# A change to a kernel

A Trainium2 kernel in raw Bass. Each change is traced through the code before it is run; then its result is given, and at the end why.

## The inputs

From the reference program:

~~~python
D_MODEL = 1024
BATCH = 1
SEQ = 128
DEPTH = 1
DEC_BATCH = 1
DEC_SEQ = 2048
PAST_LEN = 256
GRID_W = 64
MIX_WIDTH = D_MODEL
POOL_WINDOWS = (2, 4, 8, 16)
POOL_WIDTH = MIX_WIDTH // 4
POOL_GROUP = POOL_WIDTH // len(POOL_WINDOWS)
ATTN_WIDTH = MIX_WIDTH - POOL_WIDTH
N_HEADS = 6
HEAD_DIM = ATTN_WIDTH // (2 * N_HEADS)
V_DIM = 2 * HEAD_DIM
IN_WIDTH = POOL_WIDTH + 3 * ATTN_WIDTH
N_EXPERTS = 16
CAPACITY_FACTOR = 2
D_EXPERT = D_MODEL
ROPE_BASE = 10000.0
EPS = 1e-6
Q_BLOCK = 128
kernel_name = "hybrid_pool_diffattn_ec_moe_diffusion_step"
_drawn_inputs = setup_inputs
def setup_inputs(seed: int = 0) -> dict:
    key = jax.random.key(seed)
    ks = jax.random.split(key, 32)
    f32 = jnp.float32
    nrm = lambda k, shape, s: jax.random.normal(k, shape, f32) * s
    D = D_MODEL
    return {
        "x_prompt": nrm(ks[0], (BATCH, SEQ, D), 1.0),
        "x_sample": nrm(ks[1], (DEC_BATCH, DEC_SEQ, D), 1.0),
        "cache_k": nrm(ks[2], (DEC_BATCH, DEPTH, PAST_LEN, N_HEADS, 2, HEAD_DIM), 1.0),
        "cache_v": nrm(ks[3], (DEC_BATCH, DEPTH, PAST_LEN, N_HEADS, V_DIM), 1.0),
        "c": nrm(ks[4], (DEC_BATCH, D), 1.0),
        "c_ctx": nrm(ks[5], (D,), 1.0),
        "norm1_g": 1.0 + nrm(ks[6], (DEPTH, D), 0.02),
        "norm2_g": 1.0 + nrm(ks[7], (DEPTH, D), 0.02),
        "w_ada": nrm(ks[8], (DEPTH, D, 6 * D), 0.5 * D ** -0.5),
        "b_ada": nrm(ks[9], (DEPTH, 6 * D), 0.02),
        "w_in": nrm(ks[10], (DEPTH, D, IN_WIDTH), D ** -0.5),
        "q_norm_g": 1.0 + nrm(ks[11], (DEPTH, HEAD_DIM), 0.02),
        "k_norm_g": 1.0 + nrm(ks[12], (DEPTH, HEAD_DIM), 0.02),
        "lambda_q1": nrm(ks[13], (DEPTH, HEAD_DIM), 0.1),
        "lambda_k1": nrm(ks[14], (DEPTH, HEAD_DIM), 0.1),
        "lambda_q2": nrm(ks[15], (DEPTH, HEAD_DIM), 0.1),
        "lambda_k2": nrm(ks[16], (DEPTH, HEAD_DIM), 0.1),
        "subln_g": 1.0 + nrm(ks[17], (DEPTH, V_DIM), 0.02),
        "w_pool": nrm(ks[18], (DEPTH, len(POOL_WINDOWS), POOL_GROUP, POOL_GROUP), POOL_GROUP ** -0.5),
        "pool_scale": 1.0 + nrm(ks[19], (DEPTH, POOL_WIDTH), 0.1),
        "w_out": nrm(ks[20], (DEPTH, MIX_WIDTH, D), MIX_WIDTH ** -0.5),
        "w_router": nrm(ks[21], (DEPTH, D, N_EXPERTS), D ** -0.5),
        "w_gate": nrm(ks[22], (DEPTH, N_EXPERTS, D, D_EXPERT), D ** -0.5),
        "w_up": nrm(ks[23], (DEPTH, N_EXPERTS, D, D_EXPERT), D ** -0.5),
        "w_down": nrm(ks[24], (DEPTH, N_EXPERTS, D_EXPERT, D), D_EXPERT ** -0.5),
    }
def setup_inputs(seed=0):
    import zlib
    import numpy as np
    out = dict(_drawn_inputs(seed))
    spreads = {}
    factors = {'cache_k': 6.348,
     'cache_v': 5.296,
     'norm1_g': 2.875,
     'norm2_g': 8.0,
     'q_norm_g': 8.0,
     'k_norm_g': 3.16,
     'lambda_q1': 8.0,
     'lambda_k1': 8.0,
     'lambda_q2': 8.0,
     'lambda_k2': 8.0,
     'subln_g': 8.0,
     'pool_scale': 4.328}
    for name, (base, spread) in spreads.items():
        noise = np.random.default_rng([zlib.crc32(name.encode()), seed]).standard_normal(out[name].shape)
        drawn = base * np.exp(spread * noise) if base else spread * noise
        out[name] = __import__('jax').numpy.asarray(drawn.astype(out[name].dtype))
    for name, factor in factors.items():
        out[name] = (out[name] * factor).astype(out[name].dtype)
    return out
~~~

## The kernel

This version passes the check below. Parts that the changes do not touch are left out, as marked.

~~~python
from contextlib import ExitStack
import numpy as np
import concourse.bass as bass
from concourse import mybir
F32 = mybir.dt.float32
F32R = mybir.dt.float32r
BF16 = mybir.dt.bfloat16
U32 = mybir.dt.uint32
ALU = mybir.AluOpType
ACT = mybir.ActivationFunctionType
AX = mybir.AxisListType.X
P = 128
D = 1024
KD = D // P
T = 2048
TP = 128
NS = T // P
NT = NS + 1
PAST = 256
NPAST = PAST // P
H = 6
HD = 64
POOL = 256
WINDOWS = (2, 4, 8, 16)
KEYS = PAST + T
# ... lines 26 to 32 left out
PAD = 8
# ... lines 34 to 40 left out
def clear_spent(pool, sems):
    for s in sems:
        pool.sem_clear(s)
class Bag:
    pass
class Slot:
    def __init__(self, h, i, j=None, odd=0, first=None):
        self.h, self.j, self.odd, self.first = h, j, odd, first
        self.i = i if j is None else first + 2 * j + odd
        ref = i if j is None else first + odd
        self.par = parity(h, ref)
        self.prev_par = 1 - self.par if ref or h >= 2 else 0
        self.zero = j is None and i == 0
        self.front, self.back, self.qkv, self.kq = kinds(h, ref)
# ... lines 55 to 73 left out
class Event:
    def __init__(self, sem, per, par=None, sync=None):
        self.sem, self.par, self.sync = sem, par, sync
        self.per, self.start, total = {}, {}, 0
        for step in all_steps():
# ... lines 79 to 90 left out
    def wait(self, eng, s, k=0):
        value = self.before(s) + k
        if isinstance(value, int):
            if value > 0:
                eng.wait_ge(self.sem, value)
        else:
            assert self.start[(s.h, s.first + s.odd)] + k > 0
            eng.wait_ge(self.sem, value)
# ... lines 99 to 106 stand in the diff
    with eng.Fori(0, (NS - 1 - first) // 2) as j:
# ... lines 108 to 111 left out
def stage_heads(nc, g, io, outs, held):
    GROUPS = ((0, 1024), (1024, KEYS))
    LAST_GROUPS = ((0, 1024), (1024, 2048), (2048, KEYS))
    BLOCKS = KEYS // P
    TGROUPS = [[0, 1]] + [list(range(b, b + 4)) for b in range(2, BLOCKS, 4)]
    W3 = 3 * P
    JOBS, LATE, SPAN = NS + 2, NS - 2, 2 * P + 2 * PAD
    sems = []
# ... lines 120 to 127 stand in the diff
            return sems[-1]
# ... lines 129 to 148 stand in the diff
        rot = sb("rot", [P, 4, HD])
        parts = sb("parts", [P, 4, 2, HD])
# ... lines 151 to 155 left out
        qTp_lent = lent("qTp_lent", 8 * P)
        qTp = sb("qTp", [P, 2, 4 * P], F32R)
# ... lines 158 to 163 stand in the diff
        cat = sb("cat_h", [P, 2, 2, P], F32R)
# ... lines 165 to 191 left out
        inv_w = sb("inv_w", [P, 2])
# ... lines 193 to 199 stand in the diff
        slabs = [x.rearrange("p (k n) -> p k n", k=KD) for x in (e_lent[:, 0:4096], e_lent[:, 4096:8192], kT_lent[:, 0:4096], hT_lent)]
        LP = T + 2 * PAD
# ... lines 202 to 204 left out
        xt = kT_lent[:, 4608:8704].rearrange("p (r d) -> p r d", r=4)
# ... lines 206 to 212 stand in the diff
        g1row = qT_lent
        gains = qTp_lent[:, 0:4 * HD].rearrange("p (u v c) -> p u v c", u=2, v=2)
        w_blk = ep
        p_tok = kTp_lent.rearrange("p (a n) -> p a n", a=2)
        picker = vp
# ... lines 218 to 223 stand in the diff
        slab2 = w_lent[:, 0:4096].rearrange("p (r k n) -> p r k n", r=2, k=KD)
        mod2 = w_lent[:, 4096:4096 + 1024]
        bias2 = w_lent[:, 5120:5120 + 1024]
        ps_s = ctx.enter_context(nc.psum_tensor("ps_s", [P, 5 * 512], F32))
# ... lines 228 to 233 stand in the diff
            return {"sample": 2 * len(LAST_GROUPS if h == H else GROUPS), "prompt": 2, None: 0}[front]
# ... lines 235 to 240 left out
        s_ready = event("s_ready", on_groups)
# ... lines 242 to 244 left out
        exp_done = event("exp_done", on_groups)
# ... lines 246 to 248 left out
        aT_ready, pv_part = event("aT_ready", on_back(5, 1)), event("pv_part", on_back(5, 1))
        aT_act = event("aT_act", lambda h, i, front, back, qkv, kq: {"sample": 5 if h == H else 4, "prompt": 1, None: 0}[back])
        aT_dve = event("aT_dve", lambda h, i, front, back, qkv, kq: 1 if back == "sample" and h < H else 0)
        o_done, o_sq_done, oms_done, orr_done, on_done, oT_ready, o_hi, o_lo = (
            event(n, on_back(1, 1)) for n in ("o_done", "o_sq_done", "oms_done", "orr_done", "on_done", "oT_ready", "o_hi", "o_lo"))
        cat_saved = [event(f"cat_saved{q}", on_back(16, 16), q) for q in range(2)]
        qkv_ready, qk_copied, v_copied = (event(n, on_qkv(1)) for n in ("qkv_ready", "qk_copied", "v_copied"))
# ... lines 256 to 262 left out
        slab_in = [sem(f"slab_in{q}") for q in range(4)]
# ... lines 264 to 270 stand in the diff
        hT_saved = [sem(f"hT_saved{q}") for q in range(2)]
# ... lines 272 to 278 left out
        pool_saved = [sem(f"pool_saved{q}") for q in range(2)]
        LATE_SAVED = 16 * (LATE // 2 + NS - LATE)
        ms_done, r4_done = event("ms4_done", on_kq(1)), event("r4_done", on_kq(1))
        sq_done = event("sq_done", on_kq(4))
        qkn_done, cos_done, rot_done, lo_done = (event(n, on_kq(1)) for n in ("qkn_done", "cos_done", "rot_done", "qk_lo"))
# ... lines 284 to 288 left out
        w_in, w_hi, w_lo = sem("w_in_h"), sem("w_hi"), sem("w_lo")
# ... lines 290 to 292 left out
        spent, g.spent = g.spent, sems
# ... lines 294 to 298 left out
        def pieces(s):
# ... lines 300 to 305 stand in the diff
            return ps_s[:, KEYS + P:KEYS + P + 64] if late(s) else ps_m[:, 0:64]
# ... lines 307 to 325 left out
        def _(sp):
# ... lines 327 to 417 left out
            with nc.allow_non_contiguous_dma(reason="1024 small constants"):
                sp.dma_start(c_raw[:, 0, :], io["c"].rearrange("b (k p) -> p (b k)", p=P)).then_inc(c_in, 16)
                sp.dma_start(c_raw[:, 1, :], io["c_ctx"].rearrange("(k p) -> p k", p=P)).then_inc(c_in, 16)
            for n in range(4):
                load_slab(n)
            sp.wait_ge(blk_zero, 2)
# ... lines 424 to 430 stand in the diff
            for n, name in enumerate(("lambda_q1", "lambda_k1", "lambda_q2", "lambda_k2")):
                sp.dma_start(parts[:, n, 0, :], io[name][0].partition_broadcast(P)).then_inc(lam_loaded, 16)
# ... lines 433 to 477 left out
            def load_first_halves(s):
# ... lines 479 to 481 left out
                bias = io["b_ada"][0, 2 * D:MODS].rearrange("(i j c) -> j i c", j=4, c=64)
                for j in range(4):
# ... lines 484 to 489 stand in the diff
                if s.h == 1 and s.zero:
# ... lines 491 to 524 left out
                if t.qkv and not t.zero:
                    cos_done.wait(sp, s, 1 if s.kq else 0)
                    sin_done.wait(sp, s, 2 if s.kq else 0)
# ... lines 528 to 533 stand in the diff
                run_steps(sp, h, body)
            sp.wait_ge(mod2_done.sem, NS + 1)
            rows = g.mod[:, 2 * D:MODS].rearrange("b (i j c) -> j b i c", j=4, c=64)
# ... lines 537 to 548 left out
        def dve_copies(s):
            return 1 if s.back == "sample" and s.h < H else 0
# ... lines 551 to 555 left out
        def _(pe):
# ... lines 557 to 625 left out
            def weighted(s, n):
                head = s.h - 1 if s.back == "sample" else s.h - 2
                blocks = TGROUPS[n] if s.back == "sample" else [0]
                if n == 4 and dve_copies(s):
                    aT_dve.wait(pe, s, 1)
                else:
                    aT_act.wait(pe, s, n + 1)
                if n == 0:
                    qk_copied.wait(pe, s)
# ... lines 635 to 654 stand in the diff
# ... lines 655 to 735 left out
            def project_pool(t):
                pe.wait_ge(x_hi, 2 * (t + 1))
                pe.wait_ge(x_lo, 2 * (t + 1))
# ... lines 739 to 746 stand in the diff
# ... lines 747 to 805 left out
            def late_body(s):
# ... lines 807 to 824 left out
                if late(p):
# ... lines 826 to 840 stand in the diff
# ... lines 841 to 890 left out
        def _(act):
# ... lines 892 to 899 left out
            def exps(s, c, some=slice(None)):
# ... lines 901 to 903 left out
                for n, (lo, hi) in list(enumerate(groups_of(s)))[some]:
# ... lines 905 to 912 left out
                    nc.scalar.activation(out, src, ACT.Exp, bias=negm[:, s.par, c:c + 1], scale=HD ** -0.5,
                                         accum_out=acc).then_inc(exp_done.sem, 1)
# ... lines 915 to 922 stand in the diff
                nc.scalar.activation(ms4[:], sq4[:], ACT.Copy, bias=EPS, scale=1.0 / HD).then_inc(ms_done.sem, 1)
# ... lines 924 to 1043 left out
            def late_body(s):
# ... lines 1045 to 1052 left out
                exps(s, 1, slice(0, 2))
# ... lines 1054 to 1059 stand in the diff
                square_out(s)
# ... lines 1061 to 1101 left out
            nc.scalar.activation(scT32[:, :, 0:2], cT[:], ACT.Silu).then_inc(c_silu, 1)
# ... lines 1103 to 1110 stand in the diff
            high_rows(0)
# ... lines 1112 to 1121 left out
        def _(pool):
# ... lines 1123 to 1164 left out
            def body(s):
                if s.h == H - 1 and s.j is None and s.i == 2:
                    qkv_ready.wait(pool, s)
                    nc.gpsimd.memset(w_lent[:, 4096:6144], 0.0).then_inc(blk_zero, 1)
                if s.h == H - 1 and s.j is None and s.i == NS - 1:
                    pool.wait_ge(past_ready, H)
                    nc.gpsimd.memset(scT_wide, 0.0).then_inc(blk_zero, 1)
                if s.kq:
                    rsqrt_kq(s)
                    rotate(s)
                if s.back:
# ... lines 1176 to 1181 stand in the diff
            nc.gpsimd.memset(g.ident[:], 0.0).then_inc(g.consts, 1)
# ... lines 1183 to 1200 left out
        def _(dve):
# ... lines 1202 to 1245 left out
            def negate(s, c):
# ... lines 1247 to 1254 left out
                else:
                    ins = nc.vector.tensor_scalar(out, mx[:, c, 2:3], mxc[:, c:c + 1], -HD ** -0.5, ALU.max, ALU.mult)
# ... lines 1257 to 1264 stand in the diff
                sin_done.wait(dve, s)
# ... lines 1266 to 1552 left out
            for n in range(4):
                mod_rows(n)
                if n >= 2:
# ... lines 1556 to 1558 left out
                    nc.vector.tensor_tensor(g1row[:, half], mod[:, 512 * n:512 * n + 512], g1row[:, half],
# ... lines 1560 to 1567 stand in the diff
# ... lines 1568 to 1589 left out
def stage_output(nc, g, io, outs, held):
    LOOP_FROM, LOOP_PAIRS = 3, 6
    sems = []
    with ExitStack() as ctx:
        def sb(name, shape, dt=F32):
            return ctx.enter_context(nc.sbuf_tensor(name, shape, dt))
# ... lines 1596 to 1609 stand in the diff
# ... lines 1610 to 1617 left out
# ... lines 1618 to 1624 stand in the diff
# ... lines 1625 to 1628 left out
        lmax_done, nmax_done, lexp_done, lrec_done, aff_done = (
            sem(n) for n in ("lmax_done", "nmax_done", "lexp_done", "lrec_done", "aff_done"))
        passed = sem("o_sync_passed")
        def run_tiles(eng, body):
            for t in range(LOOP_FROM):
                body(t, t % 2, 0, t // 2)
# ... lines 1635 to 1640 left out
        spent, g.spent = g.spent, sems
        block = ctx.enter_context(nc.Block())
        @block.sync
        def _(sp):
            def hold(sem_, value):
                wait_positive(sp, sem_, value)
                if not isinstance(value, int):
                    sp.sem_inc(passed, 1)
            def tile_of(t):
# ... lines 1650 to 1656 stand in the diff
                src = io["x_prompt"][0] if prompt else io["x_sample"][0].rearrange("(t p) d -> t p d", p=P)[
# ... lines 1658 to 1667 left out
            def body(t, par, prompt, before):
                if not isinstance(t, int):
                    load_cat(t + 1, 1 - par)
                    load_x(t + 1, 1 - par, 0)
                elif 0 < t < NT - 1:
                    load_cat(t + 1, 1 - par)
                    load_x(t + 1, 1 - par, int(t + 1 == NS))
                if isinstance(t, int) and t == 1:
                    for n in range(3):
                        load_row(1, n, gate_in)
                store(t, par, prompt, before)
# ... lines 1679 to 1691 stand in the diff
# ... lines 1692 to 1698 left out
        def _(pe):
            def turn(t, par):
                wait_positive(pe, h2_done, t + 1)
                wait_positive(pe, h2T_done, 2 * t)
                for half in range(2):
                    for k in range(4 * half, 4 * half + 4):
                        mm = nc.tensor.transpose(ps_t[:, half, (k % 4) * P:(k % 4) * P + P], h2[:, par, k * P:k * P + P],
                                                 g.ident[:])
                    mm.then_inc(h2T_ready, 1)
# ... lines 1708 to 1717 left out
# ... lines 1718 to 1731 stand in the diff
                mm.then_inc(y_ready, 1)
                if not (isinstance(t, int) and t == 0):
                    logits(t - 1, 1 - par)
            run_tiles(pe, body)
            turn(NT - 1, 0)
# ... lines 1737 to 1746 stand in the diff
# ... lines 1747 to 1759 left out
            def body(t, par, prompt, before):
# ... lines 1761 to 1765 left out
                wait_positive(dve, y_ready, t + 1)
                for half in range(2):
                    sl = slice(512 * half, 512 * half + 512)
                    nc.vector.tensor_tensor(x1[:, par, sl], ps_y[:, par, half, :], rows[:, prompt, 0, sl],
                                            ALU.mult).then_inc(gated, 1)
                wait_positive(dve, x_in[par], 16 * before + 16)
                wait_positive(dve, gated, 2 * t + 2)
                nc.vector.tensor_tensor(x1[:, par, :], x1[:, par, :], xt[:, par, :], ALU.add).then_inc(x1_done, 1)
# ... lines 1774 to 1786 left out
                nc.vector.tensor_tensor(h2[:, par, :], h2[:, par, :], rows[:, prompt, 1, :], ALU.add).then_inc(h2_done, 1)
            run_tiles(dve, body)
# ... lines 1789 to 1797 stand in the diff
# ... lines 1798 to 1804 left out
            def body(t, par, prompt, before):
                if not (isinstance(t, int) and t == 0):
                    copies(t - 1)
                    exponentials(t - 1)
                wait_positive(act, x1_done, t + 1)
                wait_positive(act, ss_done, t)
                wait_positive(act, ms_done, t)
                nc.scalar.activation(junk[:], x1[:, par, :], ACT.Square, accum_out=ss[:, par:par + 1]).then_inc(ss_done, 1)
# ... lines 1813 to 1816 left out
        def _(pool):
            def body(t, par, prompt, before):
                wait_positive(pool, ms_done, t + 1)
                wait_positive(pool, scaled, t - 1)
                nc.gpsimd.tensor_tensor(rinv[:, par:par + 1], ms[:, par:par + 1], g.nhalf[:, 0:1],
# ... lines 1822 to 1828 stand in the diff
    g.h2p = ctx.enter_context(nc.sbuf_tensor("h2_prompt", [P, D], F32))
    g.gate2 = ctx.enter_context(nc.sbuf_tensor("gate2", [P, 2, D], F32))
    g.raw_in = [ctx.enter_context(nc.semaphore(f"raw_in{q}")) for q in range(RAW)]
    g.w_hi, g.w_lo, g.h2p_in, g.gate2_in = (
        ctx.enter_context(nc.semaphore(n)) for n in ("e_whi", "e_wlo", "h2p_in", "gate2_in"))
# ... lines 1834 to 1837 left out
def stage_select(nc, g, io, held):
    ROUNDS, STEPS, SIGNED, LIFT = 10, 8, 1024, 2.0 ** 100
    sems = []
    with ExitStack() as ctx:
        def sb(name, shape, dt=F32):
            return ctx.enter_context(nc.sbuf_tensor(name, shape, dt))
        def sem(name):
            sems.append(held.enter_context(nc.semaphore(name)))
            return sems[-1]
# ... lines 1847 to 1878 left out
        spread, turned, turned_s, turned_p, made_lanes = (sem(n) for n in ("spread", "sel_turned", "sel_act", "sel_dve", "made_lanes"))
        tried, judged, found_digit, th_ready, counted = (sem(n) for n in ("tried", "judged", "found_digit", "th_ready", "counted"))
        odd_made, bound_made, lift_done, tallied, halved = (
            sem(n) for n in ("odd_made", "bound_made", "lift_done", "tallied", "halved"))
        step, ranks, iotas, low_part = sem("sel_step"), sem("ranks"), sem("iotas"), sem("low_part")
        RATIO = CAP // CAPP
        spent, g.spent = g.spent, sems
# ... lines 1886 to 1897 left out
        def _(dve):
# ... lines 1899 to 1921 left out
            for n in range(2):
                dve.wait_ge(turned_s, n + 1)
                nc.vector.tensor_scalar(odd[:, 512 * n:512 * n + 512].bitcast(U32), affT[:, 512 * n:512 * n + 512].bitcast(U32),
                                        1, None, ALU.bitwise_or).then_inc(odd_made, 1)
            dve.wait_ge(turned, 4)
# ... lines 1927 to 1933 stand in the diff
# ... lines 1934 to 1953 left out
                if shared:
                    nc.vector.scalar_tensor_tensor(bound[:], digit[:], offset[:, 1:2], cand[:], ALU.bitwise_or,
                                                   ALU.bitwise_or).then_inc(bound_made, 1)
# ... lines 1957 to 1965 stand in the diff
            wide_done = made[0]
# ... lines 1967 to 2001 left out
        def _(pool):
# ... lines 2003 to 2007 left out
# ... lines 2008 to 2024 stand in the diff
# ... lines 2025 to 2027 left out
# ... lines 2028 to 2033 stand in the diff
                act.wait_ge(turned, n + 1)
                src = ps_w[:, n, :] if n < 4 else ps_rp[:, 0:P]
                nc.scalar.copy(affT[:, 512 * n:min(512 * n + 512, NT * P)], src).then_inc(turned_s, 1)
            for r in range(ROUNDS - 1):
# ... lines 2038 to 2045 left out
                if s < EARLY:
# ... lines 2047 to 2049 left out
                    sl = slice(1024 * second, 1024 * second + 1024)
# ... lines 2051 to 2058 left out
            def turn(n):
                pe.wait_ge(spread, n // 2 + 1 if n < 4 else 2)
                for t in range(4 * n, min(4 * n + 4, NT)):
                    at = (t % 4) * P
                    mm = nc.tensor.transpose(ps_w[:, n, at:at + P] if n < 4 else ps_rp[:, 0:P],
                                             wide[:, t].rearrange("p k e -> p (k e)"), g.ident[:])
                mm.then_inc(turned, 1)
# ... lines 2066 to 2088 left out
def stage_experts(nc, g, io, outs):
# ... lines 2090 to 2092 left out
    with ExitStack() as ctx:
        def sb(name, shape, dt=F32):
            return ctx.enter_context(nc.sbuf_tensor(name, shape, dt))
        def sem(name):
            sems.append(ctx.enter_context(nc.semaphore(name)))
            return sems[-1]
        raw, w, h2p, gate2 = g.raw, g.ew, g.h2p, g.gate2
# ... lines 2100 to 2121 left out
        raw_in, w_hi, w_lo, h2p_in, gate2_in = g.raw_in, g.w_hi, g.w_lo, g.h2p_in, g.gate2_in
# ... lines 2123 to 2151 left out
            def body(e, before, more):
                for s in range(0 if before else RAW, SLABS):
                    if not before and s == RAW:
                        sp.wait_ge(gathered, 32)
                    n = SLABS * e + s
                    wait_positive(sp, w_lo, n - RAW + 1)
                    if not isinstance(e, int):
                        sp.sem_inc(passed, 1)
                    sp.dma_start(raw[:, s % RAW, :].rearrange("p (k n) -> p k n", n=256), slab_source(io, e, s)
                                 ).then_inc(raw_in[s % RAW], 16)
# ... lines 2162 to 2189 left out
            def body(e, before, more):
                if more:
                    gather(e + 1)
                scatter(e, more)
# ... lines 2194 to 2218 left out
            def turn(e, p):
                if p == 0:
                    wait_positive(pe, gathered, 32 * e + 32)
                    wait_positive(pe, found_done, 2 * e + 2)
                bank = turned_at(e, p)
                wait_positive(pe, xT_lo, 0 if isinstance(e, int) and e == 0 else PAIRS * e + p)
                for m in range(2):
                    at = (2 * p + m) * P
                    for n in range(2):
                        mm = nc.tensor.transpose(bank[:, m, n * P:n * P + P], xg[:, n, at:at + P], g.ident[:])
                mm.then_inc(xT_ready, 1)
# ... lines 2230 to 2464 left out
def build(nc, io, outs, stop=None):
    g = Bag()
    g.mod = nc.dram_tensor("mod_d", (2, MODS), F32).ap()
    g.hT = nc.dram_tensor("hT_d", (NT, P, 2 * KD * P), F32).ap()
    g.cat = nc.dram_tensor("cat_d", (NT, P, KD, 2, P), F32).ap()
# ... lines 2470 to 2472 left out
        def sb(name, shape, dt=F32):
            return ctx.enter_context(nc.sbuf_tensor(name, shape, dt))
# ... lines 2475 to 2477 left out
        g.spent = []
# ... lines 2479 to 2485 left out
        g.vals = sb("vals", [P, NT, NE, 5], BF16)
# ... lines 2487 to 2496 left out
    half = HD // 2
# ... lines 2498 to 2509 left out
    for w, width in enumerate(WINDOWS):
        rows = slice(64 * (w % 2), 64 * (w % 2) + 64)
# ... lines 2512 to 2529 left out
    io = {name: nc.dram_tensor(name, a.shape, F32, kind="ExternalInput").ap() for name, a in arrays.items()}
# ... lines 2531 to 2534 left out
~~~

## The check

Each version is built for the chip and then run in the instruction-level simulator with its race detector on. The run must end, and the outputs must be finite and agree with the reference within bounds. A version can fail by a data race, a semaphore race, a deadlock, NaN or inf, wrong values, a read of memory that it has not written, or a refusal by the build. The simulator fills memory that was never written with NaN and refuses most reads of bytes that still belong to an earlier tile.

## Change 1, to the kernel above

~~~diff
--- before.py
+++ after.py
@@ -99,8 +99,15 @@
             if self.sync and eng is self.sync[0]:
                 eng.sem_inc(self.sync[1], 1)
 PIECES_FROM, PIECES = 3, 12
+SPLIT_FROM, LOWS, KS_AHEAD = 4, 4, 4
+def aligned(address):
+    return -(-address // 32) * 32
 PIECE = KD * 3 * P // PIECES
 def run_steps(eng, h, body):
+    if h == H:
+        for i in range(NT):
+            body(Slot(h, i))
+        return
     first = PIECES_FROM + (2 if h <= 1 else 0)
     for i in range(first):
         body(Slot(h, i))
@@ -120,8 +127,8 @@
     with ExitStack() as ctx:
         def sb(name, shape, dt=F32):
             return ctx.enter_context(nc.sbuf_tensor(name, shape, dt))
-        def lent(name, width):
-            with nc.sbuf_tensor(name, [P, width], F32) as x:
+        def lent(name, width, dt=F32):
+            with nc.sbuf_tensor(name, [P, width], dt) as x:
                 return x[:]
         def sem(name):
             sems.append(held.enter_context(nc.semaphore(name)))
@@ -129,20 +136,26 @@
         sync_passed = sem("sync_passed")
         def event(name, per, par=None):
             return Event(sem(name), per, par, (nc.sync, sync_passed))
+        g.home = {"kT": aligned(nc.sbuf_base)}
         kT_lent = lent("kT_lent", 4 * KEYS)
         kT = sb("kT", [P, 2, 2, KEYS], F32R)
         kTp_lent = lent("kTp_lent", 4 * P)
         kTp = sb("kTp", [P, 2, 2, P], F32R)
+        g.home["v"] = aligned(nc.sbuf_base)
+        v_rounded = lent("v_rounded", 2 * BLOCKS * P, F32R)
         v = sb("v", [P, 2, BLOCKS, P])
         vp = sb("vp", [P, 2, P])
+        g.home["w_raw"] = aligned(nc.sbuf_base)
+        w_raw_rounded = lent("w_raw_rounded", KD * W3, F32R)
         w_raw = sb("w_raw", [P, KD, 3, P])
+        g.home["w"] = aligned(nc.sbuf_base)
         w_lent = lent("w_lent", 4 * KD * W3)
         w = sb("w", [P, 2, 2, KD, W3], F32R)
+        g.home["hT"] = aligned(nc.sbuf_base)
         hT_lent = lent("hT_lent", 4 * KD * P)
         hT = sb("hT", [P, 2, 2, KD, P], F32R)
         tab = sb("tab", [P, 2, 2, 4, HD])
         qk = sb("qk", [P, 4, HD])
-        qk2 = sb("qk2", [P, 4, HD])
         qkn = sb("qkn", [P, 4, HD])
         cosp = sb("cosp", [P, 4, HD])
         sinp = sb("sinp", [P, 4, HD])
@@ -158,6 +171,7 @@
         e = sb("e", [P, 2, 2, KEYS])
         ep = sb("ep", [P, 2, P])
         aT = sb("aT", [P, 2, 4 * P])
+        aT_fifth = sb("aT_fifth", [P, 4 * P])
         o = sb("o", [P, P])
         o_sq = sb("o_sq", [P, P])
         on = sb("on", [P, P])
@@ -193,7 +207,6 @@
         edge = sb("edge", [P, 2, 2, PAD])
         pscale = sb("pscale", [P, 2])
         pTp = sb("pTp", [P, 2, TP + 2 * PAD])
-        sums_prompt = sb("sums_prompt", [P, 2, TP + 2 * PAD])
         pooled_prompt = sb("pooled_prompt", [P, 2, P])
         e_lent = e[:].rearrange("p a b k -> p (a b k)")
         other = W3 * KD * 2
@@ -206,7 +219,7 @@
         wp = w[:].rearrange("p a l k n -> p (a l k n)")[:, other:other + 4096].rearrange("p (l k n) -> p l k n", l=2, k=KD)
         mod = w_lent[:, other + 4096:other + 6144]
         scT32 = cosp[:].rearrange("p j d -> p (j d)").rearrange("p (k c) -> p k c", k=KD)
-        quarter = qk2[:, 0, 0:32]
+        quarter = sinp[:, 0, 0:32]
         rows_p = w_lent[:, other + 4096:other + 6144].rearrange("p (v d) -> p v d", v=2)
         rows_s = v[:].rearrange("p a b c -> p (a b c)")[:, BLOCKS * P:BLOCKS * P + 2 * D].rearrange("p (v d) -> p v d", v=2)
         wp_raw = v[:].rearrange("p a b c -> p (a b c)")[:, NPAST * P:NPAST * P + KD * POOL].rearrange("p (k n) -> p k n", k=KD)
@@ -218,6 +231,7 @@
         cat_early = aT[:].rearrange("p a n -> p (a n)").rearrange("p (q t l n) -> p q t l n", q=2, t=2, l=2)
         late_at = kT_lent[:, 2 * KEYS:4 * KEYS]
         pooled_early = e_lent[:, 0:512].rearrange("p (q n) -> p q n", q=2)
+        sums_prompt = aT_fifth[:, 0:2 * (TP + 2 * PAD)].rearrange("p (s n) -> p s n", s=2)
         sums_early = e_lent[:, 512:512 + 2 * SPAN].rearrange("p (s n) -> p s n", s=2)
         sums_late = late_at[:, 3072:3072 + 2 * SPAN].rearrange("p (s n) -> p s n", s=2)
         scT_wide = past_parts[:].rearrange("p t c l d -> p (t c l d)")[:, 0:256].rearrange("p (k c) -> p k c", k=KD)
@@ -228,6 +242,25 @@
         ps_t = ctx.enter_context(nc.psum_tensor("ps_t", [P, 2, 512], F32))
         ps_m = ctx.enter_context(nc.psum_tensor("ps_m", [P, 512], F32))
         qT_dram = nc.dram_tensor("qT_d", (2, NS, P, 2 * P), F32).ap()
+        def wo_slice(n):
+            if n < 6:
+                return w[:].rearrange("p a l k n -> p (a l k n)")[:, other + D * n:other + D * n + D]
+            if n < 10:
+                return hT[:].rearrange("p a l k c -> p (a l k c)")[:, D * (n - 6):D * (n - 6) + D]
+            if n < 13:
+                return w_raw_rounded[:, D * (n - 10):D * (n - 10) + D]
+            at = 2 * KEYS - 3 * D + D * (n - 13)
+            return kT[:].rearrange("p h c n -> p (h c n)")[:, at:at + D]
+        def raw_slice(n):
+            if n < 10:
+                return hT_lent[:, D * (n - 6):D * (n - 6) + D]
+            if n < 13:
+                return w_raw[:].rearrange("p k c n -> p (k c n)")[:, D * (n - 10):D * (n - 10) + D]
+            at = 2 * KEYS - 3 * D + D * (n - 13)
+            return kT_lent[:, at:at + D]
+        g.wo = [[wo_slice(KD * b + k) for k in range(KD)] for b in range(2)]
+        wo_raw = [raw_slice(KD + k) for k in range(KD)]
+        g.cat_first = v_rounded[:, 0:KD * 2 * P].rearrange("p (k l n) -> p k l n", k=KD, l=2)
         def on_front(n_s, n_p):
             return lambda h, i, front, back, qkv, kq: {"sample": n_s, "prompt": n_p, None: 0}[front]
         def on_groups(h, i, front, back, qkv, kq):
@@ -264,7 +297,7 @@
         ada_done, mod_done, a_row, picked = (sem(n) for n in ("ada_done", "mod_done", "a_row", "picked"))
         rows_ready, rows_copied, pads_zero = sem("rows_ready"), sem("rows_copied"), sem("pads_zero")
         rows_p_ready, rows_p_copied = sem("rows_p_ready"), sem("rows_p_copied")
-        wp_in, wp_hi, wp_lo = sem("wp_in"), sem("wp_hi"), sem("wp_lo")
+        side_in, side_hi, side_lo = sem("side_in"), sem("side_hi"), sem("side_lo")
         x_in = [sem(f"x_in{q}") for q in range(4)]
         ss_done, msx_done, rinv_done, xs_done = (sem(n) for n in ("ss_done", "msx_done", "rinv_done", "xs_done"))
         xT_ready, x_hi, x_lo = sem("xT_ready"), sem("x_hi"), sem("x_lo")
@@ -300,6 +333,8 @@
             return (s.j is not None or PIECES_FROM <= s.i < NS - 1) and 1 <= s.h < H - 1
         def piece_of(s):
             return s.i - PIECES_FROM
+        def split_of(s):
+            return s.i - SPLIT_FROM if s.h == H and SPLIT_FROM <= s.i < SPLIT_FROM + KD else None
         def out_at(s):
             return ps_s[:, KEYS:KEYS + P] if late(s) else ps_t[:, 0, 2 * P:3 * P]
         def mod_at(s):
@@ -424,7 +459,7 @@
             sp.dma_start(mod[0:2], io["b_ada"][0, 0:2 * D].partition_broadcast(2)).then_inc(b_in, 16)
             load_x(0)
             sp.dma_start(g1row, io["norm1_g"][0].partition_broadcast(P)).then_inc(g1_in, 16)
-            sp.dma_start(wp_raw, io["w_in"][0].rearrange("(k p) n -> p k n", p=P)[:, :, 0:POOL]).then_inc(wp_in, 16)
+            sp.dma_start(wp_raw, io["w_in"][0].rearrange("(k p) n -> p k n", p=P)[:, :, 0:POOL]).then_inc(side_in, 16)
             load_x(1)
             load_weights(0)
             load_x(2)
@@ -484,6 +519,21 @@
                     for b in range(2):
                         dst = bias2[32 * j + b:32 * j + b + 1].rearrange("p (i c) -> p i c", c=64)
                         sp.dma_start(dst, bias[j:j + 1]).then_inc(mod2_in, 16)
+            def load_out(s):
+                qkv_ready.wait(sp, s)
+                s_ready.wait(sp, s)
+                for k in range(KD):
+                    sp.dma_start(wo_raw[k], io["w_out"][0, k * P:k * P + P, :]).then_inc(side_in, 16)
+            def load_first_rows(s):
+                first = Slot(H, 1)
+                sp.wait_ge(side_in, 16 + 16 * KD)
+                cat_saved[first.par].wait(sp, first, 16)
+                cat_saved[1 - first.par].wait(sp, first)
+                sp.wait_ge(pool_saved[0], LATE_SAVED)
+                sp.wait_ge(pool_saved[1], 16 * (LATE // 2))
+                pv_part.wait(sp, s)
+                sp.dma_start(g.cat_first.bitcast(F32).rearrange("p k l n -> p (k l n)"),
+                             g.cat[0].rearrange("p k l c -> p (k l c)")).then_inc(side_in, 16)
             def body(s):
                 if s.zero and s.h < H:
                     load_past(s.h)
@@ -528,6 +578,10 @@
                     load_tab(t)
                 if s.h == H - 1 and s.j is None and s.i == 2:
                     load_first_halves(s)
+                if s.h == H and s.i == 2:
+                    load_out(s)
+                if s.h == H and s.i == NS - 1:
+                    load_first_rows(s)
             for t in range(NT):
                 first_pass(Slot(0, t))
             for h in range(1, H + 1):
@@ -635,20 +689,23 @@
                     v_copied.wait(pe, s)
                     mod2_done.wait(pe, s)
                     o_done.wait(pe, s)
+                turned = aT_fifth[:] if n == 4 and dve_copies(s) else aT[:, n % 2]
                 for m, b in enumerate(blocks):
                     vals = v[:, head % 2, b, :] if s.back == "sample" else vp[:, head % 2, :]
                     last = BLOCKS - 1 if s.back == "sample" else 0
-                    mm = nc.tensor.matmul(ps_m[:, 0:P], aT[:, n % 2, m * P:m * P + P], vals, start=(b == 0),
+                    mm = nc.tensor.matmul(ps_m[:, 0:P], turned[:, m * P:m * P + P], vals, start=(b == 0),
                                           stop=(b == last))
                 mm.then_inc(pv_part.sem, 1)
             def attention_back(s):
                 if s.front != "sample":
                     turn(s, 0)
                 turn(s, 1)
-                for n in range(5):
+                for n in range(2):
                     weighted(s, n)
-                    if n + 2 < 5:
-                        turn(s, n + 2)
+                    turn(s, n + 2)
+                turn(s, 4)
+                for n in range(2, 5):
+                    weighted(s, n)
             def project(s, ks):
                 if ks[0] == 0:
                     if s.h:
@@ -739,8 +796,8 @@
                 if t:
                     pe.wait_ge(p_copied, t)
                 else:
-                    pe.wait_ge(wp_hi, 1)
-                    pe.wait_ge(wp_lo, 1)
+                    pe.wait_ge(side_hi, 1)
+                    pe.wait_ge(side_lo, 1)
                 for k in range(KD):
                     for a, b in ((0, 0), (0, 1), (1, 0)):
                         mm = nc.tensor.matmul(ps_s[:, 2048:2048 + POOL], hT[:, t % 2, a, k, :], wp[:, b, k, :],
@@ -826,15 +883,28 @@
                     mx_part.wait(pe, s, 2 * maxima_of(s))
                     turn_out(p)
                 turn(s, 3)
+            def first_rows(k):
+                for a, b in ((0, 0), (0, 1), (1, 0)):
+                    for half in range(2):
+                        nc.tensor.matmul(ps_s[:, 512 * half:512 * half + 512], g.cat_first[:, k, a, :],
+                                         g.wo[b][k][:, 512 * half:512 * half + 512], start=(k == 0 and a + b == 0), stop=False)
             def last_body(s):
                 p = previous(s)
                 turn(p, 4)
                 weighted(p, 3)
                 weighted(p, 4)
+                pe.wait_ge(side_in, 16 + 16 * KD + 16)
+                pe.wait_ge(side_hi, 1 + KD)
+                pe.wait_ge(side_lo, 1 + LOWS * KD)
+                exp_done.wait(pe, s)
+                first_rows(0)
                 turn(s, 0)
+                first_rows(1)
                 weighted(s, 0)
                 turn_out(p)
+                first_rows(2)
                 o_lo.wait(pe, s)
+                first_rows(3)
                 turn_out(s)
             def body(s):
                 if late(s):
@@ -915,8 +985,9 @@
             def squares_kq(s):
                 qk_copied.wait(act, s)
                 ms_done.wait(act, s)
+                rot_done.wait(act, s)
                 for j in range(4):
-                    nc.scalar.activation(qk2[:, j, :], qk[:, j, :], ACT.Square,
+                    nc.scalar.activation(cosp[:, j, :], qk[:, j, :], ACT.Square,
                                          accum_out=sq4[:, j:j + 1]).then_inc(sq_done.sem, 1)
                 sq_done.wait(act, s, 4)
                 r4_done.wait(act, s)
@@ -1054,6 +1125,10 @@
                 copy_turned(s, 3)
                 exps(s, 1, slice(2, None))
                 copy_turned(s, 4)
+                if split_of(s) is not None:
+                    k = split_of(s)
+                    act.wait_ge(side_in, 16 + 16 * KD)
+                    nc.scalar.copy(g.wo[0][k], wo_raw[k]).then_inc(side_hi, 1)
             def last_body(s):
                 square_out(previous(s))
                 copy_turned(s, 0)
@@ -1103,8 +1178,8 @@
             nc.scalar.activation(scT[:], cT[:], ACT.Silu).then_inc(c_silu, 1)
             square_rows(0)
             copy_spread(1)
-            act.wait_ge(wp_in, 16)
-            nc.scalar.copy(wp[:, 0], wp_raw).then_inc(wp_hi, 1)
+            act.wait_ge(side_in, 16)
+            nc.scalar.copy(wp[:, 0], wp_raw).then_inc(side_hi, 1)
             square_rows(1)
             copy_spread(0)
             split_rest(0)
@@ -1176,6 +1251,13 @@
                     oms_done.wait(pool, s, 1)
                     on_done.wait(pool, s)
                     nc.gpsimd.tensor_tensor(orr[:], oms[:], g.nhalf[:, 0:1], ALU.pow).then_inc(orr_done.sem, 1)
+                if split_of(s) is not None:
+                    k = split_of(s)
+                    pool.wait_ge(side_hi, 1 + k + 1)
+                    for n in range(LOWS):
+                        sl = slice(D // LOWS * n, D // LOWS * (n + 1))
+                        nc.gpsimd.tensor_tensor(g.wo[1][k][:, sl], wo_raw[k][:, sl],
+                                                g.wo[0][k][:, sl].bitcast(F32), ALU.subtract).then_inc(side_lo, 1)
                 if s.kq:
                     low_kq(s)
             nc.gpsimd.memset(g.nhalf[:], -0.5).then_inc(g.consts, 1)
@@ -1257,8 +1339,8 @@
                 ins.then_inc(negm_done.sem, 1)
             def copy_fifth(s):
                 aT_ready.wait(dve, s, 5)
-                pv_part.wait(dve, s, 3)
-                nc.vector.tensor_copy(aT[:, 0, 0:len(TGROUPS[4]) * P], ps_t[:, 0, 0:len(TGROUPS[4]) * P]).then_inc(aT_dve.sem, 1)
+                pv_part.wait(dve, s)
+                nc.vector.tensor_copy(aT_fifth[:], ps_t[:, 0, :]).then_inc(aT_dve.sem, 1)
             def normal_kq(s):
                 r4_done.wait(dve, s, 1)
                 cos_done.wait(dve, s)
@@ -1560,8 +1642,8 @@
                                             ALU.mult).then_inc(a_row, 1)
             for t in range(2):
                 means(t)
-            dve.wait_ge(wp_hi, 1)
-            nc.vector.tensor_tensor(wp[:, 1], wp_raw, wp[:, 0].bitcast(F32), ALU.subtract).then_inc(wp_lo, 1)
+            dve.wait_ge(side_hi, 1)
+            nc.vector.tensor_tensor(wp[:, 1], wp_raw, wp[:, 0].bitcast(F32), ALU.subtract).then_inc(side_lo, 1)
             scale_rows(0)
             scale_rows(1)
             low_rows(0)
@@ -1596,14 +1678,23 @@
         def sem(name):
             sems.append(held.enter_context(nc.semaphore(name)))
             return sems[-1]
-        w_raw = sb("wo_raw", [P, KD, D])
-        w = sb("wo", [P, 2, KD, D], F32R)
-        rows = sb("mod_rows", [P, 2, 3, D])
-        g2 = sb("g2", [P, D])
-        cat = sb("cat_o", [P, 2, KD, 2, P], F32R)
+        def fill_to(name, address):
+            start = aligned(nc.sbuf_base)
+            assert start <= address
+            if start < address:
+                sb(name, [P, (address - start) // 4])
+            assert aligned(nc.sbuf_base) == address
+        fill_to("wo_in_kT", g.home["kT"] + 4 * 2 * KEYS)
         xt = sb("x_o", [P, 2, D])
         x1 = sb("x1", [P, 2, D])
+        g2 = sb("g2", [P, D])
+        fill_to("free_kT", g.home["v"])
+        sb("cat_first", [P, KD * 2 * P])
         h2 = sb("h2", [P, 2, D])
+        fill_to("wo_in_raw", g.home["w"])
+        rows = sb("mod_rows", [P, 2, 3, D])
+        fill_to("wo_in_w", g.home["hT"] + 4 * 4 * KD * P)
+        cat = [g.cat_first, sb("cat_second", [P, KD, 2, P], F32R)[:]]
         h2T = sb("h2T", [P, KD, P])
         junk = sb("junk_o", [P, D])
         w_router = sb("w_router_sb", [P, KD, NE])
@@ -1618,7 +1709,6 @@
         ps_y = ctx.enter_context(nc.psum_tensor("ps_y", [P, 2, 2, 512], F32))
         ps_t = ctx.enter_context(nc.psum_tensor("o_ps_t", [P, 2, 512], F32))
         ps_l = ctx.enter_context(nc.psum_tensor("ps_l", [P, 512], F32))
-        wraw_in, whi, wlo = [sem(f"wo_in{k}") for k in range(KD)], sem("wo_hi"), sem("wo_lo")
         gate_in, rows_in, rows_made = sem("gate_in"), sem("rows_in"), sem("rows_made")
         cat_in, x_in = [sem("cat_in0"), sem("cat_in1")], [sem("xo_in0"), sem("xo_in1")]
         x1_saved, h2_saved = [sem("x1_saved0"), sem("x1_saved1")], [sem("h2_saved0"), sem("h2_saved1")]
@@ -1650,7 +1740,7 @@
                 return bass.ds(t, 1)
             def load_cat(t, par):
                 hold(y_ready, t - 1)
-                sp.dma_start(cat[:, par].bitcast(F32).rearrange("p k l c -> p (k l c)"),
+                sp.dma_start(cat[par].bitcast(F32).rearrange("p k l c -> p (k l c)"),
                              g.cat[tile_of(t)].rearrange("o p k l c -> (o p) (k l c)")).then_inc(cat_in[par], 16)
             def load_x(t, par, prompt):
                 hold(x1_done, t - 1)
@@ -1679,13 +1769,10 @@
             def load_row(b, n, landed):
                 at = (2 + n) * D
                 sp.dma_start(rows[:, b, n, :], g.mod[b, at:at + D].partition_broadcast(P)).then_inc(landed, 16)
-            for k in range(KD):
-                sp.dma_start(w_raw[:, k, :], io["w_out"][0, k * P:k * P + P, :]).then_inc(wraw_in[k], 16)
-                if k == 0:
-                    load_cat(0, 0)
+            sp.sem_inc(cat_in[0], 16)
+            load_cat(1, 1)
             load_row(0, 0, gate_in)
             load_x(0, 0, 0)
-            load_cat(1, 1)
             sp.dma_start(g2[:], io["norm2_g"][0].partition_broadcast(P)).then_inc(rows_in, 16)
             load_row(0, 2, rows_in)
             sp.dma_start(w_router[:], io["w_router"][0].rearrange("(k p) e -> p k e", p=P)).then_inc(rows_in, 16)
@@ -1718,14 +1805,11 @@
             def body(t, par, prompt, before):
                 wait_positive(pe, cat_in[par], 16 * before + 16)
                 wait_positive(pe, gated, 2 * t - 2)
-                for k in range(KD):
-                    if isinstance(t, int) and t == 0:
-                        pe.wait_ge(whi, k + 1)
-                        pe.wait_ge(wlo, k + 1)
+                for k in range(KS_AHEAD if isinstance(t, int) and t == 0 else 0, KD):
                     for a, b in ((0, 0), (0, 1), (1, 0)):
                         for half in range(2):
-                            mm = nc.tensor.matmul(ps_y[:, par, half, :], cat[:, par, k, a, :],
-                                                  w[:, b, k, 512 * half:512 * half + 512],
+                            mm = nc.tensor.matmul(ps_y[:, par, half, :], cat[par][:, k, a, :],
+                                                  g.wo[b][k][:, 512 * half:512 * half + 512],
                                                   start=(k == 0 and a + b == 0), stop=(k == KD - 1 and a == 1))
                     if k == 6 and not (isinstance(t, int) and t == 0):
                         turn(t - 1, 1 - par)
@@ -1737,10 +1821,6 @@
             logits(NT - 1, 0)
         @block.vector
         def _(dve):
-            for k in range(KD):
-                dve.wait_ge(whi, k + 1)
-                nc.vector.tensor_tensor(w[:, 1, k, :], w_raw[:, k, :], w[:, 0, k, :].bitcast(F32),
-                                        ALU.subtract).then_inc(wlo, 1)
             def make_rows(b):
                 dve.wait_ge(gate_in if b else rows_in, 16 * 4)
                 nc.vector.scalar_tensor_tensor(rows[:, b, 2, :], rows[:, b, 2, :], 1.0, g2[:], ALU.add,
@@ -1789,9 +1869,6 @@
             softmax(NT - 1)
         @block.scalar
         def _(act):
-            for k in range(KD):
-                act.wait_ge(wraw_in[k], 16)
-                nc.scalar.copy(w[:, 0, k, :], w_raw[:, k, :]).then_inc(whi, 1)
             def exponentials(t):
                 wait_positive(act, nmax_done, t + 1)
                 wait_positive(act, aff_done, t)
@@ -1822,7 +1899,7 @@
                                         ALU.pow).then_inc(rinv_done, 1)
             clear_spent(pool, spent)
             run_tiles(pool, body)
-RAW, RING, EARLY = 4, 3, 3
+RAW, RING, EARLY = 4, 3, 2
 def open_weights(nc, g, ctx):
     g.raw = ctx.enter_context(nc.sbuf_tensor("e_raw", [P, RAW, 2048], F32))
     g.ew = ctx.enter_context(nc.sbuf_tensor("e_w", [P, RING, 2, 2048], F32R))
@@ -1927,7 +2004,6 @@
             nc.vector.tensor_copy(affT[:, 512 * 3:512 * 4], ps_w[:, 3, :]).then_inc(turned_p, 1)
             dve.wait_ge(turned_p, 1)
             dve.wait_ge(turned_s, 4)
-            round_steps = []
             for r in range(ROUNDS):
                 shift = 3 * (ROUNDS - 1 - r)
                 shared = r + 1 < ROUNDS
@@ -1957,9 +2033,6 @@
                     dve.wait_ge(bound_made, r + 2)
                 else:
                     linked(nc.vector.tensor_tensor(cand[:], digit[:], cand[:], ALU.bitwise_or))
-                if r >= 1:
-                    round_steps.append(made[0])
-            g.round_steps = round_steps
             settled()
             linked(nc.vector.tensor_copy(wide[:, 0, :, :].rearrange("p k e -> p (k e)").bitcast(U32), cand[:, 0:1].broadcast_to([P, P])))
             linked(nc.vector.tensor_copy(wide[:, 1, :, :].rearrange("p k e -> p (k e)").bitcast(U32), cand[:, 1:2].broadcast_to([P, P])))
@@ -2008,17 +2081,7 @@
             for n in range(2):
                 nc.gpsimd.affine_select(out=tri[:, n, :], in_=ones[:, n, :], compare_op=ALU.is_gt, fill=0.0, base=0,
                                         pattern=[[1, P]], channel_multiplier=-1).then_inc(tri_made, 1)
-            clear_spent(pool, spent)
-            for s in range(EARLY):
-                pool.wait_ge(g.w_hi, s + 1)
-                for n in range(4):
-                    if n % 2 == 0:
-                        pool.wait_ge(step, g.round_steps[2 * s + n // 2])
-                    sl = slice(512 * n, 512 * n + 512)
-                    nc.gpsimd.tensor_tensor(g.ew[:, s, 1, sl], g.raw[:, s, sl], g.ew[:, s, 0, sl].bitcast(F32),
-                                            ALU.subtract).then_inc(low_part, 1)
-                pool.wait_ge(low_part, 4 * s + 4)
-                pool.sem_inc(g.w_lo, 1)
+            pool.wait_ge(odd_made, 2)
             nc.gpsimd.iota(g.slots[:], [[1, CAP]], base=1, channel_multiplier=0,
                            allow_small_or_imprecise_dtypes=True).then_inc(iotas, 1)
             nc.gpsimd.iota(g.vals[:, :, :, 0], [[0, NT], [0, NE]], base=0, channel_multiplier=1,
@@ -2028,6 +2091,16 @@
             nc.gpsimd.memset(g.tile_off[:], 0.0).then_inc(iotas, 1)
             pool.wait_ge(iotas, 4)
             nc.gpsimd.memset(g.tile_off[:, 0:1], float(T)).then_inc(iotas, 1)
+            clear_spent(pool, spent)
+            for s in range(EARLY):
+                pool.wait_ge(g.w_hi, s + 1)
+                for n in range(4):
+                    pool.wait_ge(bound_made, 4 * s + n + 3)
+                    sl = slice(512 * n, 512 * n + 512)
+                    nc.gpsimd.tensor_tensor(g.ew[:, s, 1, sl], g.raw[:, s, sl], g.ew[:, s, 0, sl].bitcast(F32),
+                                            ALU.subtract).then_inc(low_part, 1)
+                pool.wait_ge(low_part, 4 * s + 4)
+                pool.sem_inc(g.w_lo, 1)
         @block.scalar
         def _(act):
             for n in (0, 1, 2, 4):
~~~

### Trace

1. The hunks, in order.
- Constants `SPLIT_FROM, LOWS, KS_AHEAD = 4, 4, 4`; `run_steps` unrolls head `H` over all `NT` = 17 slots.
- `lent` takes a dtype.
- `g.home` records addresses; F32R aliases `v_rounded`, `w_raw_rounded`; `qk2` removed.
- `aT_fifth` [P, 512] added.
- `sums_prompt` tensor removed; `quarter` moves to `sinp`; `sums_prompt` becomes a view of `aT_fifth`.
- `wo_slice`, `raw_slice`, `g.wo`, `wo_raw` place `w_out` in `w`, `hT`, `w_raw`, `kT`; `g.cat_first` is a view in `v`.
- `wp_in/hi/lo` renamed `side_in/hi/lo`; `split_of` added.
- SP: `load_out` at slot (H, 2), `load_first_rows` at (H, 15).
- PE: `weighted` reads `aT_fifth`; `attention_back` reordered; `first_rows` writes `ps_s[:, 0:1024]`.
- ACT: squares go to `cosp` behind `rot_done`; high halves of `w_out`.
- Pool: low halves of `w_out`.
- DVE: `copy_fifth` writes `aT_fifth` behind a weaker `pv_part` wait.
- `stage_output`: layout by `fill_to`; `w_out` load and split removed; tile 0 starts at k = 4.
- `EARLY` 3 to 2; `round_steps` removed; Pool in `stage_select` reordered, waits on `bound_made`.

2. Do the `w_out` slices overlap? `other` = 384·8·2 = 6144; n = 0..5 cover `w` 6144..12288, its full end. n = 6..9 fill `hT` (4096). n = 10..12 fill `w_raw` (3072). n = 13..15 start at 4608 − 3072 = 1536 and end at 4608, the first head half of `kT`. `g.wo[0]` is n = 0..7, `g.wo[1]` is n = 8..15, and `wo_raw[k]` is the same bytes as `g.wo[1][k]`. `g.wo[0][6..7]` sit in `hT` 0..2048, raw k = 0, 1 in `hT` 2048..4096. All sixteen slices are disjoint.

3. Are those regions free at `load_out`? It waits `qkv_ready.wait(sp, s)` and `s_ready.wait(sp, s)` at slot (6, 2), so every projection and score group of earlier slots is complete. `kT` half 0 belongs to an even head; the sample front at h = 6 is head 5, half 1. `kinds` is left out, as is the last use of `slab2`, `mod2`, `bias2`; those lie in `w_lent` 0..6144, below `other`, so no slice touches them.

4. Semaphore counts of the split. `side_in`: 16 from `wp_raw`, then 8 × 16, total 144 = `16 + 16 * KD`. ACT waits for the full 144, which only all eight DMAs give. `load_first_rows` waits for 144 itself before adding 16, so ACT's 144 is unambiguous; 160 is the total of all the increments. `split_of` gives k = 0..7 at i = 4..11. `side_hi`: 1, then 2..9; Pool waits `1 + k + 1` = 2 at k = 0, 9 at k = 7; PE waits 9. `side_lo`: 1 + 4·8 = 33 = `1 + LOWS * KD`. The first increment of `side_lo` comes from DVE long before. The ACT copy sits in `late_body`; `late` is left out, and whether i = 4..11 of head 6 are all late slots is not printed.

5. Pool's in-place subtract. Output `g.wo[1][k][:, sl]` and input `wo_raw[k][:, sl]` are the same elements, exact overlap. ACT's read of `wo_raw[k]` is complete by `side_hi`. All operands are SBUF, so GpSimd may reach them. The Trainium skill does not say whether GpSimd may write F32R.

6. `load_first_rows` writes `v_rounded` 0..2048, inside head half 0 (2304 wide). At h = 6 the sample back uses head 5, half 1; `rows_s` is in half 1 too. `pv_part.wait(sp, s)` at i = 15 covers all earlier readers of half 0. The DRAM read of `g.cat[0]` waits on `cat_saved` of both parities through slot (6, 1) and on `pool_saved[0]` at `LATE_SAVED` = 16·(7 + 2) = 144 and `pool_saved[1]` at 112. The incrementing stores are left out.

7. `attention_back`, new order: turn 0, turn 1, weighted 0, turn 2, weighted 1, turn 3, turn 4, weighted 2, 3, 4. Turn 4 now precedes weighted 2. Does it wait on something that follows weighted 2? It reuses bank 0 of `ps_t`, which needs ACT's copy 2, which needs turn 2 and weighted 0 (reader of `aT[:, 0]`); both are issued earlier. `turn` is left out. `copy_fifth` waits `aT_ready` 5 and `pv_part.wait(dve, s)`, the total of earlier slots, which includes the previous reader of `aT_fifth`. `TGROUPS[4]` = [14..17], 512 columns, equal to the old width. `weighted(s, 4)` waits `aT_dve` 1 before reading. With `dve_copies` false at h = 6, `turned` stays `aT[:, n % 2]`. No cycle appears in these lines. Users of `sums_prompt` are left out.

8. `first_rows` in PSUM. It writes banks 0 and 1 of `ps_s` after `exp_done.wait(pe, s)`, the exps of all earlier slots. Does the slot of `last_body` itself use those banks? `out_at` is column 2304, bank 4, or `ps_t`; `turn` uses `ps_t`, `weighted` uses `ps_m`. The body calls `turn(s, 0)` and `weighted(s, 0)` with no scores, a prompt back. `start=True` comes at k = 0, a = b = 0, once per half, each in its own bank. The Trainium skill, "PSUM — Partial Sum Buffer", states that a first matmul clears bits only in its own bank, so the interleaved transposes in banks 4 to 7 leave this group intact.

9. The continuation in `stage_output`. `ps_y` is the first printed PSUM tensor, [P, 2, 2, 512]; tile 0 has par 0, banks 0 and 1, as `ps_s` 0..1024. k = 4..7 run with `start` false and add onto bits set by `first_rows(0..3)`; that page states that data and bits belong to physical PSUM and persist. `stop` comes at k = 7. DVE then reads `ps_y` under a name that wrote every element. Nothing printed writes banks 0 or 1 in between.

10. SBUF layout, offsets from `home["kT"]` in bytes. `wo_in_kT`, which ends at 18432, protects n = 13..15. `xt`, `x1`, `g2` take 8192 + 8192 + 4096, ending at 38912. `home["v"]` = 36864 + 2048 = 38912: equal, the assertion holds. `cat_first` 8192 and `h2` 8192 end at 55296; `home["w_raw"]` = 38912 + 18432 + 1024 = 58368, so `h2` stays clear. `home["w"]` = 70656; `rows` is 24576 bytes, exactly `other`·4. The fill ends at the end of `hT`. The fills assume `stage_output` starts at or below `home["kT"]` + 18432; parts of `build` are left out. `g.wo` and `g.cat_first` are read under the names `w`, `hT`, `w_raw_rounded`, `kT`, `v_rounded` that wrote them, and the fillers are never written.

11. `cat_in[0]`: `sp.sem_inc` gives 16 for tile 0; tile 2's load holds on `y_ready` 1, which follows PE's wait for 16, and brings 32. The write to `cat[0]` is thereby behind tile 0's reads. The removed `whi`, `wlo` waits are replaced by PE's waits in `last_body`.

12. `cosp` as junk output: `rot_done.wait(act, s)` covers the earlier reader of `cosp`; the next writer follows `qkn`, hence `r4_done`, `ms_done` and `sq_done` 4. The previous cos write precedes `rot_done`. Users of `quarter` are left out.

13. `stage_select`. `bound_made` is waited at r + 2 after round r and incremented once before the rounds and once in each round that is `shared`, r = 0..8, so it reaches 10. Pool waits 3..6 for s = 0 and 7..10 for s = 1; the largest, 10, is reached. `odd_made` reaches 2 without Pool beyond `tri_made`. The iotas move earlier than before. The experts' use of `EARLY` is left out.

14. Counts, slices and addresses all close exactly, and no printed line gives a certain fault. Possible ones, in order: a race on `sinp` or `aT_fifth` in unprinted early code, then an ownership refusal at the cross-stage reads. The riskiest new access is the accumulation carried from `ps_s` into `ps_y`, closed by `exp_done.wait(pe, s)` and the per-bank `start=(k == 0 and a + b == 0)`. The version is expected to pass.

Verdict before the run: it passes the check (chance of passing: 62 in 100).

### Result

The version read memory that it had not written, or went out of bounds.

~~~text
RuntimeError: Attempt to read data for psum tensor ps_y (id: 4) accessed memory that's potentially conflicting with
  - ps_s (line 241, 
~~~

## Trying a fix

The message, cut after `line 241`, a number belonging to `ps_s`, refuses a read of `ps_y` whose bytes are still held by `ps_s`. `first_rows` writes k = 0..3 into `ps_s[:, 0:1024]`. With `KS_AHEAD` = 4, tile 0 of `stage_output` starts at k = 4, so its first matmul has `start` false and must read the old sum, but addresses `ps_y[:, 0, half, :]`. Nothing has written those bytes under `ps_y`. Step 9 followed physical data and bits, not the name. Starting at k = 0 would undo the work ahead. Instead tile 0 has to keep the `ps_s` view, both in its matmuls and in DVE's gating read; later tiles start afresh under `ps_y`. The SBUF reads of `g.wo` and `g.cat_first` already keep their writers' names.

~~~diff
--- before.py
+++ after.py
@@ -260,4 +260,5 @@
             return kT_lent[:, at:at + D]
         g.wo = [[wo_slice(KD * b + k) for k in range(KD)] for b in range(2)]
+        g.y_first = ps_s[:, 0:1024].rearrange("p (h n) -> p h n", h=2)
         wo_raw = [raw_slice(KD + k) for k in range(KD)]
         g.cat_first = v_rounded[:, 0:KD * 2 * P].rearrange("p (k l n) -> p k l n", k=KD, l=2)
@@ -1708,4 +1709,8 @@
         lrec = sb("lrec", [P, 1])
         ps_y = ctx.enter_context(nc.psum_tensor("ps_y", [P, 2, 2, 512], F32))
+        def y_of(t, par, half):
+            if isinstance(t, int) and t == 0:
+                return g.y_first[:, half, :]
+            return ps_y[:, par, half, :]
         ps_t = ctx.enter_context(nc.psum_tensor("o_ps_t", [P, 2, 512], F32))
         ps_l = ctx.enter_context(nc.psum_tensor("ps_l", [P, 512], F32))
@@ -1809,5 +1814,5 @@
                     for a, b in ((0, 0), (0, 1), (1, 0)):
                         for half in range(2):
-                            mm = nc.tensor.matmul(ps_y[:, par, half, :], cat[par][:, k, a, :],
+                            mm = nc.tensor.matmul(y_of(t, par, half), cat[par][:, k, a, :],
                                                   g.wo[b][k][:, 512 * half:512 * half + 512],
                                                   start=(k == 0 and a + b == 0), stop=(k == KD - 1 and a == 1))
@@ -1847,5 +1852,5 @@
                 for half in range(2):
                     sl = slice(512 * half, 512 * half + 512)
-                    nc.vector.tensor_tensor(x1[:, par, sl], ps_y[:, par, half, :], rows[:, prompt, 0, sl],
+                    nc.vector.tensor_tensor(x1[:, par, sl], y_of(t, par, half), rows[:, prompt, 0, sl],
                                             ALU.mult).then_inc(gated, 1)
                 wait_positive(dve, x_in[par], 16 * before + 16)
~~~

All eight k of tile 0 and its gating read now name `ps_s`, so no read crosses owners. Tile 1 uses the other two banks. Tile 2 returns to banks 0 and 1 with `start` true after `gated` reaches 2, so `ps_y` takes them over by writing. No allocation or semaphore count changes. The remaining risk is a later fault hidden so far, chiefly in `stage_select` with `EARLY` at 2 or in the unprinted stage code; passing is likelier than not. Chance of passing: 76 in 100.

The patched version passed the check.

The run confirms that tile 0 under the `ps_s` view passes the check; the patched version was not run on a chip. If `ps_y[:, 0]` lies on the first two banks of `ps_s`, which is likely, the addresses stay the same and only the check is quieted. Neither overlap nor work ahead is given up. The sentence "Step 9 followed physical data and bits, not the name" holds for the accumulating matmuls only: for DVE's read that step argued from "a name that wrote every element".

## Why change 1 failed

The deciding rule comes from the check: most reads of bytes that still belong to an earlier tensor are refused, and an accumulating matmul counts as such a read. The printed part of the message names no instruction, but tile 0's matmul at k = 4 is the first printed access under `ps_y`, and a mere write there would have taken the bytes over before DVE's read. Before the change, tile 0 began at k = 0 with `start` true and overwrote the bytes first.

The Trainium skill, "PSUM — Partial Sum Buffer", states that tensors aliasing a bank share its bits. With coinciding allocations, a chip would likely sum correctly (not run).

The trace in hindsight. Step 9 went wrong at "DVE then reads `ps_y` under a name that wrote every element". The words hold for DVE's own read, since k = 4..7 address every element under `ps_y`, but the step took DVE for the first reader, although it had just said that k = 4..7 "add onto bits set by `first_rows(0..3)`". That addition uses the old contents before any write under the new name. Step 10 made the right kind of name check for `g.wo` and `g.cat_first`; the PSUM output needed it too.

Step 14 was also false in calling the access closed by `exp_done.wait(pe, s)` and the per-bank `start`; those settle order and bits, not ownership. It listed an ownership refusal only as possible, and its statement that "no printed line gives a certain fault" was false, since both matmul lines are printed. The suspected races on `sinp` and `aT_fifth` concern lines that the patched version keeps, and the check reported none there. The counts and offsets in steps 2, 4 and 6 recount correctly.

To carry over. When a PSUM accumulation is begun under one tensor and continued with `start` false, count each continuing matmul as a read for this check. Its output must name the tensor that wrote those bytes, not merely the same banks.
